# A change to a kernel

A Trainium2 kernel in raw Bass. Each change is traced through the code before it is run; then its result is given, and at the end why.

## The inputs

From the reference program:

~~~python
D_MODEL = 1024
BATCH = 1
SEQ = 512
DEPTH = 1
DEC_BATCH = 1
DEC_SEQ = 256
PAST_LEN = 128
D_MIX = D_MODEL
ATTN_WIDTH = D_MIX // 2
POOL_WIDTH = D_MIX - ATTN_WIDTH
V_HEAD_DIM = 128
MLA_HEADS = ATTN_WIDTH // V_HEAD_DIM
QK_NOPE_DIM = 128
QK_ROPE_DIM = 64
QK_DIM = QK_NOPE_DIM + QK_ROPE_DIM
Q_LORA_RANK = 384
KV_LORA_RANK = 256
ROPE_THETA = 10000.0
Q_BLOCK = 128
POOL_WINDOWS = (2, 4, 8, 16)
N_POOL_GROUPS = len(POOL_WINDOWS)
POOL_CH = POOL_WIDTH // N_POOL_GROUPS
IN_WIDTH = Q_LORA_RANK + KV_LORA_RANK + QK_ROPE_DIM + POOL_WIDTH
N_GROUPS = 4
EXPERTS_PER_GROUP = 8
N_EXPERTS = N_GROUPS * EXPERTS_PER_GROUP
TOP_K = 2
EXPERT_HIDDEN = 256
EPS = 1e-6
kernel_name = "hymba_mla_pool_hmoe_encoder"
_drawn_inputs = setup_inputs
def setup_inputs(seed: int = 0) -> dict:
    key = jax.random.key(seed)
    ks = jax.random.split(key, 22)
    f32 = jnp.float32
    def nrm(k, shape, fan_in):
        return jax.random.normal(k, shape, f32) * (fan_in ** -0.5)
    def gain(k, shape):
        return 1.0 + 0.1 * jax.random.normal(k, shape, f32)
    return {
        "x_prompt": jax.random.normal(ks[0], (BATCH, SEQ, D_MODEL), f32),
        "x_sample": jax.random.normal(ks[1], (DEC_BATCH, DEC_SEQ, D_MODEL), f32),
        "g_attn_norm": gain(ks[2], (DEPTH, D_MODEL)),
        "w_in": nrm(ks[3], (DEPTH, D_MODEL, IN_WIDTH), D_MODEL),
        "g_q_lat": gain(ks[4], (DEPTH, Q_LORA_RANK)),
        "g_kv_lat": gain(ks[5], (DEPTH, KV_LORA_RANK)),
        "w_uq": nrm(ks[6], (DEPTH, Q_LORA_RANK, MLA_HEADS * QK_DIM), Q_LORA_RANK),
        "w_ukv": nrm(ks[7], (DEPTH, KV_LORA_RANK, MLA_HEADS * (QK_NOPE_DIM + V_HEAD_DIM)), KV_LORA_RANK),
        "g_q_head": gain(ks[8], (DEPTH, QK_DIM)),
        "g_k_head": gain(ks[9], (DEPTH, QK_DIM)),
        "w_pool": nrm(ks[10], (DEPTH, N_POOL_GROUPS, POOL_CH, POOL_CH), POOL_CH),
        "pool_scale": gain(ks[11], (DEPTH, POOL_WIDTH)),
        "w_out": nrm(ks[12], (DEPTH, D_MIX, D_MODEL), D_MIX),
        "g_ffn_norm": gain(ks[13], (DEPTH, D_MODEL)),
        "w_group_router": nrm(ks[14], (DEPTH, D_MODEL, N_GROUPS), D_MODEL),
        "b_group_router": 0.01 * jax.random.normal(ks[15], (DEPTH, N_GROUPS), f32),
        "w_expert_router": nrm(ks[16], (DEPTH, D_MODEL, N_EXPERTS), D_MODEL),
        "b_expert_router": 0.01 * jax.random.normal(ks[17], (DEPTH, N_EXPERTS), f32),
        "w_gate": nrm(ks[18], (DEPTH, N_EXPERTS, D_MODEL, EXPERT_HIDDEN), D_MODEL),
        "w_up": nrm(ks[19], (DEPTH, N_EXPERTS, D_MODEL, EXPERT_HIDDEN), D_MODEL),
        "w_down": nrm(ks[20], (DEPTH, N_EXPERTS, EXPERT_HIDDEN, D_MODEL), EXPERT_HIDDEN),
    }
def setup_inputs(seed=0):
    import zlib
    import numpy as np
    out = dict(_drawn_inputs(seed))
    spreads = {}
    factors = {'g_q_lat': 3.152,
     'g_q_head': 3.731,
     'g_k_head': 3.481,
     'b_group_router': 46.914,
     'b_expert_router': 4.928}
    for name, (base, spread) in spreads.items():
        noise = np.random.default_rng([zlib.crc32(name.encode()), seed]).standard_normal(out[name].shape)
        drawn = base * np.exp(spread * noise) if base else spread * noise
        out[name] = __import__('jax').numpy.asarray(drawn.astype(out[name].dtype))
    for name, factor in factors.items():
        out[name] = (out[name] * factor).astype(out[name].dtype)
    return out
~~~

## The kernel

This version passes the check below. Parts that the changes do not touch are left out, as marked.

~~~python
from contextlib import ExitStack
import numpy as np
import concourse.bass as bass
from concourse import mybir
from concourse.alu_op_type import AluOpType as ALU
F32 = mybir.dt.float32
F32R = mybir.dt.float32r
BF16 = mybir.dt.bfloat16
I32 = mybir.dt.int32
U32 = mybir.dt.uint32
ACT = mybir.ActivationFunctionType
AX = mybir.AxisListType
P = 128
D = 1024
KD = D // P
SEQS = (512, 256)
T = sum(SEQS)
NT = T // P
FIRST = (0, SEQS[0] // P)
TILES = tuple(s // P for s in SEQS)
H = 4
DN, DR, DV = 128, 64, 128
DQK = DN + DR
RQ, RKV = 384, 256
KQ, KKV = RQ // P, RKV // P
NU = 512
NG, GC = 4, 128
IN_W = RQ + RKV + DR + NU
WINDOWS = (2, 4, 8, 16)
HALO = max(WINDOWS) // 2
BANDW = P + 2 * HALO
EG, EPG = 4, 8
E = EG * EPG
FH = 256
LANE = 64
PAIRS = E // 2
PASSES = T // LANE
BLOCK = 2 * LANE * PAIRS
ROW = D + E
EPS = 1e-6
SCALE = float(DQK) ** -0.5
BIG = 1e30
C_ID, C_LTRI, C_COS, C_SIN = 0, P, 2 * P, 2 * P + 4 * DR
C_IOTA = C_SIN + 4 * DR
C_EBASE = C_IOTA + E
C_W = C_EBASE + E
# ... lines 47 to 78 left out
def build(nc, a, out):
    table = nc.dram_tensor("token_rows", [T + P, ROW], F32, kind="Internal").ap()
    slot_table = nc.dram_tensor("slot_tokens", [PASSES * BLOCK, 1], I32, kind="Internal").ap()
    ctx = ExitStack()
    with ctx:
        def sem(name):
            return ctx.enter_context(nc.semaphore(name))
        def region(size, *groups):
            got = []
            for group in groups:
                with ExitStack() as one:
                    used = 0
                    for name, shape, dt in group:
                        got.append(one.enter_context(nc.sbuf_tensor(name, shape, dt)))
                        used += (int(np.prod(shape[1:])) * (2 if dt == BF16 else 4) + 31) // 32 * 32
                    assert used <= size, (group[0][0], used, size)
            hold = group[0][0] + "_region"
            ctx.enter_context(nc.sbuf_tensor(hold, [P, size // 4], F32))
            return got
# ... lines 98 to 105 left out
        ATT_FLOATS = 12 * 512 + 2 * T + NG * 3 * BANDW + NG * GC + 16
        W_BYTES = 2 * (2 * KD * FH + 2 * D) * 4
        (w1, w_in_lo, w_uq_lo, q_x, w_out_lo, o_lo, w_out_raw0) = region(
            W_BYTES,
            [("expert_w1", [P, 2, 3, 2 * D], F32)],
            [("w_in_lo", [P, KD, IN_W], F32R), ("w_uq_lo", [P, KQ, H * DQK], F32R), ("q_x", [P, H, DR], F32)],
            [("w_out_lo", [P, KD, D], F32R), ("o_lo", [P, H, T], F32R), ("w_out_raw0", [P, D], F32)])
        (qT, kT, w_in_hi, w_in_raw0, w_uq_raw, o_hi, pool_hi, w_out_hi, pool_lo0, w2, xT, s_act, hid, hT) = region(
            2 * H * T * 4 + KD * IN_W * 4,
            [("qT", [P, H, T], F32), ("kT", [P, H, T], F32), ("w_in_hi", [P, KD, IN_W], F32R)],
            [("w_in_raw0", [P, KD, RQ], F32), ("w_uq_raw", [P, KQ, H * DQK], F32)],
            [("o_hi", [P, H, T], F32R), ("pool_hi", [P, NG, T], F32R), ("w_out_hi", [P, KD, D], F32R),
             ("pool_lo0", [P, 2, T], F32R)],
            [("expert_w2", [P, 2, 3, 2 * D], F32), ("xT", [P, 2, KD, P], F32), ("s_act", [P, 2, FH], F32),
# ... lines 120 to 131 left out
        (w_uq_hi, w_ukv, x_sb, xn, aT_hi, aT_lo, cn, cT_hi, cT_lo, cT_kv, junk, q_n, q_r, k_n, k_raw, k_r, rope_t, rope_k, rope_tab, stats,
         p_sb, pT, dT, band, w_pool, a_stat, w_out_raw1, w_out_raw2, _, pool_lo2, w0) = region(
# ... lines 134 to 146 left out
            [("expert_w0", [P, 2, 3, 2 * D], F32)])
        w_out_raw = (w_out_raw0, w_out_raw1, w_out_raw2)
        pool_lo = (pool_lo0, pool_lo2)
        weights = (w0, w1, w2)
        w_in_raw = (w_in_raw0, w_in_raw1, w_in_raw2)
        W_CUTS = (0, RQ, RQ + RKV + DR, IN_W)
        g_rope = q_x
        ps = ctx.enter_context(nc.psum_tensor("ps", [P, 8, 512], F32))
# ... lines 155 to 162 left out
        w_out_in = [sem(f"w_out_in{b}") for b in range(3)]
        w_out_hi_done, w_out_lo_done = sem("w_out_hi_done"), sem("w_out_lo_done")
        x_res_in, g_ffn_in = sem("x_res_in"), sem("g_ffn_in")
        part_in = [sem(f"weights_part{n}_in") for n in range(6)]
# ... lines 167 to 175 left out
        k_sq, k_ss, k_ms, k_eps, k_rstd, v_done = (sem(n) for n in ("k_sq", "k_ss", "k_ms", "k_eps", "k_rstd", "v_done"))
        qn_done, qx_done, kn_done, rope_step, qr_done, kr_done = (
            sem(n) for n in ("qn_done", "qx_done", "kn_done", "rope_step", "qr_done", "kr_done"))
        qn_tr, kn_tr, r_tr, qT_done, kT_done, rT_done = (
            sem(n) for n in ("qn_tr", "kn_tr", "r_tr", "qT_done", "kT_done", "rT_done"))
# ... lines 181 to 193 left out
            def __init__(self, prefix, o):
                self.o = o
                self.gathered = [sem(f"{prefix}gathered{b}") for b in range(3 if o == 0 else 1)]
                self.x_tr, self.x_act, self.x_dve = sem(prefix + "x_tr"), sem(prefix + "x_act"), sem(prefix + "x_dve")
                self.gu_mm, self.silu_done = sem(prefix + "gu_mm"), sem(prefix + "silu_done")
                self.gate_done, self.hid_done = sem(prefix + "gate_done"), sem(prefix + "hid_done")
                self.h_tr, self.hT_done, self.y_mm = sem(prefix + "h_tr"), sem(prefix + "hT_done"), sem(prefix + "y_mm")
                self.y_act, self.y_dve, self.added = sem(prefix + "y_act"), sem(prefix + "y_dve"), sem(prefix + "added")
# ... lines 202 to 204 left out
        def w_gu(b, lane, k, g):
            return weights[b][:, lane, g, k * FH:(k + 1) * FH]
        def w_dn(b, lane, k, n):
            return weights[b][:, lane, 2, k * D + n * 512:k * D + (n + 1) * 512]
        units = [(s, hp, qt) for hp in range(2) for s in range(2) for qt in range(TILES[s])]
        last_of_head = [m for m, (s, hp, qt) in enumerate(units) if qt == TILES[s] - 1]
        def x_dram(i):
            s = 0 if i < FIRST[1] else 1
            r = (i - FIRST[s]) * P
            return a["x_prompt" if s == 0 else "x_sample"][0, r:r + P, :]
        def load_pair(sp, j, b, parts=range(6)):
            for n in parts:
                what, lane = n // 2, n % 2
                if n >= 3:
                    sp.wait_ge(part_in[n - 3], 16 * (j + 1))
                elif not (isinstance(j, int) and j == 0):
                    sp.wait_ge(part_in[n + 3], 16 * j)
                name, k = ("w_gate", "w_up", "w_down")[what], 2 if what == 2 else KD
                src = a[name][0, bass.ds(PAIRS * lane + j, 1)].rearrange("e (p k) f -> p (e k f)", k=k)
                sp.dma_start(weights[b][:, lane, what, :], src).then_inc(part_in[n], 16)
        def pe_y_free(pe, j):
            if isinstance(j, int) and j == 0:
                return
            pe.wait_ge(main.y_act, j)
            pe.wait_ge(main.y_dve, j)
        def run_pairs(eng, pair):
            for b in range(3):
                pair(b, 0, b, False)
            with eng.Fori(1, PAIRS // 3) as i:
                for b in range(3):
                    pair(3 * i + b, i, b, False)
            pair(PAIRS - 1, PAIRS // 3, 0, True)
        def passes_counter(eng):
            before = eng.alloc_register("more_before")
            eng.reg_mov(before, 0)
            def run(j, again):
                todo = eng.value_load(counts_i[0:1, 3, bass.ds(j, 1)], min_val=0, max_val=PASSES - 1)
                with eng.If(todo > 0):
                    with eng.Fori(1, todo + 1) as p:
                        n = eng.snap(before)
                        again(n, p)
                        eng.reg_add(before, before, 1)
            return run
        def y_free(eng, q, n):
            if q is over:
                if not (isinstance(n, int) and n == 0):
                    eng.wait_ge(over.added, 16 * n)
            elif not (isinstance(n, int) and n < 3):
                eng.wait_ge(main.added, 16 * (n - 2))
        def pT_copy(eng, m, u):
            s, hp, qt = units[m]
            eng.wait_ge(p_tr, 2 * m + u + 1)
            g = sum(1 for x in last_of_head if x < m)
            if g >= 1:
                eng.wait_ge(pv_done, 2 * g)
            dst = pT[:, u, 0:TILES[s], qt * P:(qt + 1) * P]
            src = ps[:, 4 + u, 0:SEQS[s]].rearrange("p (c t) -> p c t", c=TILES[s])
            if u == 0:
                eng.activation(dst, src, ACT.Copy).then_inc(pT_act, 1)
            else:
                eng.tensor_copy(dst, src).then_inc(pT_dve, 1)
        def o_place(m):
            s, hp, qt = units[m]
            return slice(FIRST[s] * P, FIRST[s] * P + SEQS[s]), SEQS[s], 2 * hp
        def o_copy(eng, m, u):
            eng.wait_ge(pv_done, 2 * last_of_head.index(m) + u + 1)
            place, n, h = o_place(m)
            if u == 0:
                eng.activation(o_hi[:, h, place], ps[:, 6, 0:n], ACT.Copy).then_inc(o_act, 1)
            else:
                eng.tensor_copy(o_hi[:, h + 1, place], ps[:, 7, 0:n]).then_inc(o_dve, 1)
        def o_split(dve, m):
            g = last_of_head.index(m)
            place, n, h = o_place(m)
            for u, high_done in ((1, o_dve), (0, o_act)):
                dve.wait_ge(high_done, g + 1)
                dve.tensor_tensor(o_lo[:, h + u, place], ps[:, 6 + u, 0:n], o_hi[:, h + u, place].bitcast(F32),
                                  ALU.subtract).then_inc(o_lo_done, 1)
        N_GAINS = 14
        block = ctx.enter_context(nc.Block())
        @block.sync
        def _(sp):
            sp.dma_start(x_sb[:, :], x_dram(0)).then_inc(x_in, 16)
            sp.dma_start(consts[:, :], a["consts"]).then_inc(consts_in, 16)
            with nc.allow_non_contiguous_dma(reason="128 short rows"):
                sp.dma_start(g_attn[:, :], a["g_attn_norm"][0].rearrange("(p k) -> p k", k=KD)).then_inc(g_attn_in, 16)
            w_in_d = a["w_in"][0].rearrange("(p k) n -> p k n", k=KD)
            def load_w_in(n):
                sp.dma_start(w_in_raw[n][:, :, :], w_in_d[:, :, W_CUTS[n]:W_CUTS[n + 1]]).then_inc(w_in_in[n], 16)
            load_w_in(0)
            gains = [
                (g_lat[:, 0:KQ], a["g_q_lat"][0].rearrange("(p k) -> p k", k=KQ)),
                (g_lat[:, KQ:], a["g_kv_lat"][0].rearrange("(p k) -> p k", k=KKV)),
                (g_nope[:, 0:1], a["g_q_head"][0, 0:DN].rearrange("(p k) -> p k", k=1)),
                (g_nope[:, 1:2], a["g_k_head"][0, 0:DN].rearrange("(p k) -> p k", k=1)),
                (g_pool[:, :], a["pool_scale"][0].rearrange("(g p) -> p g", p=P)),
                (tok_ids[:, :], a["tokens"]),
                (w_router[:, :, 0:EG], a["w_group_router"][0].rearrange("(p k) n -> p k n", k=KD)),
                (w_router[:, :, EG:], a["w_expert_router"][0].rearrange("(p k) n -> p k n", k=KD)),
            ]
            half = DR // 2
            for n, name in enumerate(("g_q_head", "g_k_head")):
                g = a[name][0:1, DN:DQK]
                gains += [(g_rope[:, 2 * n, :], g.partition_broadcast(P)),
                          (g_rope[:, 2 * n + 1, 0:half], g[:, half:DR].partition_broadcast(P)),
                          (g_rope[:, 2 * n + 1, half:DR], g[:, 0:half].partition_broadcast(P))]
            with nc.allow_non_contiguous_dma(reason="a few hundred short rows"):
                for dst, src in gains:
                    sp.dma_start(dst, src).then_inc(gains_in, 16)
            assert len(gains) == N_GAINS
            load_w_in(1)
            sp.wait_ge(xn_done, 1)
            sp.dma_start(x_sb[:, :], x_dram(1)).then_inc(x_in, 16)
            load_w_in(2)
            sp.dma_start(w_uq_raw[:, :, :], a["w_uq"][0].rearrange("(p k) n -> p k n", k=KQ)).then_inc(w_up_in, 16)
            sp.dma_start(w_ukv[:, :, :], a["w_ukv"][0].rearrange("(p k) n -> p k n", k=KKV)).then_inc(w_up_in, 16)
            sp.dma_start(slot_table.rearrange("(a b) c -> a (b c)", a=P),
                         a["slots"].rearrange("(a b) c -> a (b c)", a=P)).then_inc(setup_dram, 16)
            sp.dma_start(table[T:T + P, :], a["zeros"]).then_inc(setup_dram, 16)
            sp.dma_start(out[T:T + P, :], a["zeros"][:, 0:D]).then_inc(setup_dram, 16)
            for i in range(2, NT):
                sp.wait_ge(xn_done, i)
                sp.dma_start(x_sb[:, :], x_dram(i)).then_inc(x_in, 16)
            sp.wait_ge(kv_mm, NT)
            sp.wait_ge(r_tr, NT)
            sp.wait_ge(qT_done, NT)
            sp.wait_ge(kT_done, NT)
            sp.wait_ge(rT_done, NT)
            sp.wait_ge(v_done, NT)
            sp.dma_start(band[:, :, :, :], a["band"].rearrange("p (g k c) -> p g k c", g=NG, k=3)).then_inc(pool_in, 16)
            sp.dma_start(w_pool[:, :, :], a["w_pool"][0].rearrange("g c d -> c g d")).then_inc(pool_in, 16)
            sp.wait_ge(q_mm, NT)
            sp.wait_ge(qr_done, NT)
            for k in range(KD):
                if k >= 3:
                    sp.wait_ge(w_out_lo_done, k - 2)
                sp.dma_start(w_out_raw[k % 3][:, :], a["w_out"][0, k * P:(k + 1) * P, :]).then_inc(w_out_in[k % 3], 16)
            sp.wait_ge(d_mm, NG)
            sp.dma_start(x_res[:, :], x_dram(0)).then_inc(x_res_in, 16)
            sp.dma_start(g_ffn[:, :], a["g_ffn_norm"].partition_broadcast(P)).then_inc(g_ffn_in, 16)
            sp.dma_start(r_bias[:, 0:EG], a["b_group_router"].partition_broadcast(P)).then_inc(g_ffn_in, 16)
            sp.dma_start(r_bias[:, EG:], a["b_expert_router"].partition_broadcast(P)).then_inc(g_ffn_in, 16)
            sp.wait_ge(mix_mm, NG)
            sp.wait_ge(dT_done, 2 * NG)
            load_pair(sp, 0, 0)
            def store_rows(i):
                sp.wait_ge(gates_done, i + 1)
                sp.dma_start(table[i * P:(i + 1) * P, :], rows[:, i % 2, :]).then_inc(rows_stored, 16)
            for i in range(NT):
                sp.wait_ge(h_done, 2 * (i + 1))
                sp.dma_start(out[i * P:(i + 1) * P, :], h_sb[:, i % 2, :]).then_inc(h_stored, 16)
                if i + 1 < NT:
                    sp.dma_start(x_res[:, :], x_dram(i + 1)).then_inc(x_res_in, 16)
                else:
                    load_pair(sp, 1, 1, range(3))
                if i >= 1:
                    store_rows(i - 1)
            load_pair(sp, 1, 1, range(3, 4))
            store_rows(NT - 1)
            sp.wait_ge(slots_stored, 2 * NT * 16)
            sp.wait_ge(counts_done, 1)
            sp.dma_start(idx_all[:, 0:PAIRS], slot_table[0:BLOCK, :].rearrange("(s j) c -> s (j c)", j=PAIRS)).then_inc(idx_in, 16)
            sp.dma_start(idx_more[:, :], slot_table[BLOCK:2 * BLOCK, :].rearrange("(s j) c -> s (j c)", j=PAIRS)).then_inc(idx_rest_in, 16)
            with nc.allow_non_contiguous_dma(reason="128 indices"):
                sp.dma_start(idx_all[:, PAIRS:], a["slots"][0:BLOCK, :].rearrange("(s j) c -> s (j c)", j=PAIRS)[:, 0:1]).then_inc(idx_rest_in, 16)
            sp.wait_ge(main.gathered[0], 16)
            load_pair(sp, 1, 1, range(4, 6))
            load_pair(sp, 2, 2)
            more = sp.alloc_register("more_total")
            sp.reg_mov(more, 0)
            def refill(j, b):
                todo = sp.value_load(counts_i[0:1, 3, bass.ds(j - 3, 1)], min_val=0, max_val=PASSES - 1)
                sp.reg_add(more, more, todo)
                passes = sp.snap(more)
                def used(kind):
                    sp.wait_ge(kind(main), j - 2)
                    sp.wait_ge(kind(over), passes)
                    sp.sem_inc(refill_go, 1)
                used(lambda q: q.gu_mm)
                load_pair(sp, j, b, range(4))
                used(lambda q: q.y_mm)
                load_pair(sp, j, b, range(4, 6))
            with sp.Fori(1, PAIRS // 3) as i:
                for b in range(3):
                    refill(3 * i + b, b)
            refill(PAIRS - 1, 0)
        @block.tensor
        def _(pe):
            def x_transposes(i):
                pe.wait_ge(xn_done, i + 1)
                if i >= 1:
                    pe.wait_ge(aT_full, 2 * i)
                if i == 0:
                    pe.wait_ge(consts_in, 16)
                for k in range(KD):
                    mm = pe.transpose(ps[:, k // 4, (k % 4) * P:(k % 4 + 1) * P], xn[:, k, :], ident)
                    if k % 4 == 3:
                        mm.then_inc(x_tr, 1)
            def split_product(dst, ks, l_hi, l_lo, r_hi, r_lo, first=True, last=True):
                for k in ks:
                    pe.matmul(dst, l_hi(k), r_hi(k), start=(first and k == ks[0]), stop=False)
                    pe.matmul(dst, l_hi(k), r_lo(k), start=False, stop=False)
                    mm = pe.matmul(dst, l_lo(k), r_hi(k), start=False, stop=(last and k == ks[-1]))
                return mm
            def project(i, n, bank, done):
                lo, hi = W_CUTS[n], W_CUTS[n + 1]
                dst = ps[:, bank, 0:hi - lo]
                if i == 0:
                    pe.wait_ge(w_in_in[n], 16)
                    for k in range(KD):
                        mm = pe.matmul(dst, aT0[:, k, :], w_in_raw[n][:, k, :], start=(k == 0), stop=(k == KD - 1))
                else:
                    pe.wait_ge(w_lo_done, n + 1)
                    mm = split_product(dst, range(KD), lambda k: aT_hi[:, k, :], lambda k: aT_lo[:, k, :],
                                       lambda k: w_in_hi[:, k, lo:hi], lambda k: w_in_lo[:, k, lo:hi])
                mm.then_inc(done, 1)
            def head_transposes(i, src, ready, done):
                pe.wait_ge(ready, i + 1)
                for h in range(H):
                    mm = pe.transpose(ps[:, 7, h * P:(h + 1) * P], src[:, h, :], ident)
                mm.then_inc(done, 1)
            def rope_transposes(i):
                pe.wait_ge(qr_done, i + 1)
                pe.wait_ge(kr_done, i + 1)
                pe.wait_ge(kT_done, i + 1)
                for n, src in enumerate((q_r, k_r)):
                    flat = src[:, :, :].rearrange("t h r -> t (h r)")
                    for hp in range(2):
                        mm = pe.transpose(ps[:, 7, (2 * n + hp) * P:(2 * n + hp + 1) * P], flat[:, hp * P:(hp + 1) * P], ident)
                mm.then_inc(r_tr, 1)
# ... lines 435 to 516 left out
            def p_transposes(m):
                s, hp, qt = units[m]
                if m >= 1:
                    pe.wait_ge(pT_act, m)
                    pe.wait_ge(pT_dve, m)
                for u in range(2):
                    pe.wait_ge(p_done, 2 * m + u + 1)
                    for c in range(TILES[s]):
                        mm = pe.transpose(ps[:, 4 + u, c * P:(c + 1) * P], p_sb[:, (2 * m + u) % 4, c * P:(c + 1) * P], ident)
                    mm.then_inc(p_tr, 1)
            def attend(m):
                s, hp, qt = units[m]
                g = last_of_head.index(m)
                pe.wait_ge(pT_act, m + 1)
                pe.wait_ge(pT_dve, m + 1)
# ... lines 532 to 552 left out
            def mix(g):
                pe.wait_ge(dT_done, 2 * (g + 1))
                if g == 0:
                    pe.wait_ge(o_lo_done, 2 * len(last_of_head))
                if g >= 2:
                    pe.wait_ge(mix_done, 4 * (g - 1))
                for s in range(2):
                    mm = pe.matmul(ps[:, 4 + 2 * (g % 2) + s, 0:SEQS[s]], w_pool[:, g, :],
                                   dT[:, g % 2, FIRST[s] * P:FIRST[s] * P + SEQS[s]], start=True, stop=True)
                mm.then_inc(mix_mm, 1)
            for m in range(len(units)):
                if m + 1 < len(units):
                    scores(m + 1)
                if m - 1 in last_of_head:
                    attend(m - 1)
                if m + 1 == len(units):
# ... lines 569 to 575 left out
            for g in range(NG):
                mix(g)
                if g + 2 < NG:
                    windows(g + 2)
            pe.wait_ge(w_out_lo_done, KD)
            pe.wait_ge(bf_set, 2)
            def out_half(i, n):
# ... lines 583 to 586 left out
                split_product(dst, range(H), lambda k: o_hi[:, k, t], lambda k: o_lo[:, k, t],
                              lambda k: w_out_hi[:, k, c], lambda k: w_out_lo[:, k, c], last=False)
                if i == 0:
                    pe.wait_ge(mix_done, 4 * NG)
                mm = split_product(dst, range(H, KD), lambda k: pool_hi[:, k - H, t],
                                   lambda k: pool_lo[(k - H) // 2][:, (k - H) % 2, t],
                                   lambda k: w_out_hi[:, k, c], lambda k: w_out_lo[:, k, c], first=False)
                mm.then_inc(o_mm, 1)
            def row_transposes(i):
                pe.wait_ge(a2_done, i + 1)
                if i >= 1:
                    pe.wait_ge(a2T_done, 2 * i)
                for k in range(KD):
                    mm = pe.transpose(ps[:, 4 + k // 4, (k % 4) * P:(k % 4 + 1) * P], rows[:, i % 2, k * P:(k + 1) * P], ident)
                mm.then_inc(a2_tr, 1)
            def logits(i):
                pe.wait_ge(a2T_done, 2 * (i + 1))
                if i >= 1:
                    pe.wait_ge(lg_bias, i)
                for k in range(KD):
                    mm = pe.matmul(ps[:, 7, 0:EG + E], a2T[:, k, :], w_router[:, k, :], start=(k == 0), stop=(k == KD - 1))
                mm.then_inc(lg_mm, 1)
            def ranks(i):
                pe.wait_ge(mask_done, i + 1)
                if i >= 1:
                    pe.wait_ge(pos_done, i)
                pe.matmul(ps[:, 6, 128:128 + E], ones_bf, m_sum[:, 0, :], start=True, stop=False)
                pe.matmul(ps[:, 6, 128:128 + E], ltri_bf, m_sum[:, 1, :], start=False, stop=True).then_inc(rank_mm, 1)
# ... lines 615 to 630 left out
            def gather_transposes(q, src, landed, uses):
                pe.wait_ge(landed, 16 * uses)
                banks = 0 if q is main else 6
                for k in range(KD):
                    mm = pe.transpose(ps[:, banks + k // 4, (k % 4) * P:(k % 4 + 1) * P], src[:, k * P:(k + 1) * P], ident)
                mm.then_inc(q.x_tr, 1)
# ... lines 637 to 649 left out
            def hidden_transposes(q, n):
                pe.wait_ge(q.hid_done, n + 1)
                for k in range(2):
                    mm = pe.transpose(ps[:, 3, k * P:(k + 1) * P], hid[:, q.o, k, :], ident)
                mm.then_inc(q.h_tr, 1)
            def down(q, b, n):
                pe.wait_ge(q.hT_done, n + 1)
                for half in range(2):
                    for k in range(2):
                        for lane in range(2):
                            r = slice(lane * LANE, (lane + 1) * LANE)
                            mm = pe.matmul(ps[r, 4 + half, :], hT[:, q.o, k, r], w_dn(b, lane, k, half),
                                           start=(k == 0), stop=(k == 1))
                mm.then_inc(q.y_mm, 1)
# ... lines 664 to 674 left out
                def again(n, p):
                    gather_transposes(over, more_rows[:, :], over.gathered[0], n + 1)
                    gate_up(over, b, n)
                    hidden_transposes(over, n)
                    pe.wait_ge(main.y_act, j + 1)
                    pe.wait_ge(main.y_dve, j + 1)
                    down(over, b, n)
                    pe.wait_ge(over.y_act, n + 1)
                    pe.wait_ge(over.y_dve, n + 1)
# ... lines 684 to 687 left out
        def _(act):
# ... lines 689 to 699 left out
            def heads_out(i, col, dst, tr, done):
                act.wait_ge(tr, i + 1)
                act.activation(dst[:, :, i * P:(i + 1) * P], ps[:, 7, :].rearrange("p (h t) -> p h t", h=H), ACT.Copy,
                               scale=g_nope[:, col:col + 1]).then_inc(done, 1)
            def round_weights(n):
                if n < 3:
                    act.wait_ge(w_in_in[n], 16)
                    src, dst = w_in_raw[n][:, :, :], w_in_hi[:, :, W_CUTS[n]:W_CUTS[n + 1]]
                else:
                    act.wait_ge(w_up_in, 32)
                    src, dst = w_uq_raw[:, :, :], w_uq_hi[:, :, :]
                act.activation(dst, src, ACT.Copy).then_inc(w_hi_done, 1)
# ... lines 712 to 769 left out
            for m, (s, hp, qt) in enumerate(units):
# ... lines 771 to 778 left out
                if m >= 1:
                    pT_copy(act, m - 1, 0)
                if m - 1 in last_of_head:
                    o_copy(act, m - 1, 0)
                if 1 <= m <= KD:
                    k = m - 1
                    act.wait_ge(w_out_in[k % 3], 16 * (k // 3 + 1))
                    act.activation(w_out_hi[:, k, :], w_out_raw[k % 3][:, :], ACT.Copy).then_inc(w_out_hi_done, 1)
            pT_copy(act, len(units) - 1, 0)
            o_copy(act, len(units) - 1, 0)
            for g in range(NG):
                act.wait_ge(d_mm, g + 1)
# ... lines 791 to 795 left out
            def route_exps(i):
                act.wait_ge(neg_g, i + 1)
                if i >= 1:
                    act.wait_ge(gates_done, i)
                act.activation(route_f[:, 160:164], route_f[:, 128:132], ACT.Exp, bias=route_f[:, 176:177],
                               accum_out=route_f[:, 177:178]).then_inc(g_exp, 1)
                act.wait_ge(e_diff, i + 1)
                act.activation(route_f[:, 179:180], route_f[:, 178:179], ACT.Exp).then_inc(e_exp, 1)
# ... lines 804 to 818 left out
            def x_copy(q, n):
                act.wait_ge(q.x_tr, n + 1)
                bank = 0 if q is main else 6
                act.activation(xT[:, q.o, 0:4, :], ps[:, bank, :].rearrange("p (k t) -> p k t", k=4), ACT.Copy).then_inc(q.x_act, 1)
            def silu(q, n):
                act.wait_ge(q.gu_mm, n + 1)
                act.activation(s_act[:, q.o, :], ps[:, 2, 0:FH], ACT.Silu).then_inc(q.silu_done, 1)
            def y_copy(q, n, buf):
                act.wait_ge(q.y_mm, n + 1)
                y_free(act, q, n)
                act.activation(y_sb[:, buf, 0:512], ps[:, 4, :], ACT.Copy).then_inc(q.y_act, 1)
            more_passes = passes_counter(act)
            def pair(j, i, b, last):
                silu(main, j)
                if not last:
                    x_copy(main, j + 1)
                y_copy(main, j, b)
                def again(n, p):
                    x_copy(over, n)
                    silu(over, n)
                    y_copy(over, n, 3)
                more_passes(j, again)
# ... lines 841 to 843 left out
        def _(dve):
            steps = {"rope": 0, "route": 0}
            def link(kind, signal, ins):
                steps[kind] += 1
                ins.then_inc(signal, 1)
                dve.wait_ge(signal, steps[kind])
# ... lines 850 to 853 left out
            def aT_copy(i):
# ... lines 855 to 860 left out
                if i >= 1:
# ... lines 862 to 864 left out
                    dve.wait_ge(aT_hi_done, i)
                    dve.tensor_tensor(aT_lo[:, :, :], xn[:, :, :], aT_hi[:, :, :].bitcast(F32), ALU.subtract).then_inc(aT_done, 1)
            def cT_copy(i):
                dve.wait_ge(c_tr, i + 1)
# ... lines 869 to 876 left out
                if i >= 1:
                    dve.wait_ge(cT_hi_done, i)
                    dve.tensor_tensor(cT_lo[:, :, :], cn[:, 0:KQ, :], cT_hi[:, :, :].bitcast(F32), ALU.subtract).then_inc(cT_done, 1)
                else:
                    kv.then_inc(cT_done, 1)
            def split_weights(n):
                dve.wait_ge(w_hi_done, n + 1)
                if n < 3:
                    c = slice(W_CUTS[n], W_CUTS[n + 1])
                    raw, hi, lo = w_in_raw[n][:, :, :], w_in_hi[:, :, c], w_in_lo[:, :, c]
                else:
                    raw, hi, lo = w_uq_raw[:, :, :], w_uq_hi[:, :, :], w_uq_lo[:, :, :]
                dve.tensor_tensor(lo, raw, hi.bitcast(F32), ALU.subtract).then_inc(w_lo_done, 1)
            def rotate(x, o, n, pt, heads, done):
                half = DR // 2
# ... lines 892 to 908 left out
            for i in range(NT):
                pt = i - FIRST[0 if i < FIRST[1] else 1]
                if i == 0:
                    split_weights(1)
                cT_copy(i)
                if i + 1 < NT:
                    aT_copy(i + 1)
                if i == 0:
                    split_weights(2)
                if i >= 1:
                    dve.wait_ge(r_tr, i)
                    dve.tensor_copy(rT[:, :, (i - 1) * P:i * P], ps[:, 7, :].rearrange("p (n t) -> p n t", n=4)).then_inc(rT_done, 1)
                dve.wait_ge(q_sq, i + 1)
                if i >= 1:
                    dve.wait_ge(q_ms, i)
                dve.tensor_reduce(stats[:, 12:16], junk[:, 0:H * DQK].rearrange("t (h w) -> t h w", h=H), AX.X, ALU.add).then_inc(q_ss, 1)
                dve.wait_ge(q_rstd, i + 1)
                if i >= 1:
                    dve.wait_ge(qn_tr, i)
                    dve.wait_ge(qr_done, i)
                r = stats[:, 20:24].rearrange("t (b h) -> t b h", b=2).unsqueeze(3)
                q = ps[:, 2:4, 0:384].rearrange("t b (h w) -> t b h w", h=2)
                dve.tensor_tensor(q_x[:, :, :].rearrange("t (b h) w -> t b h w", b=2), q[:, :, :, DN:],
                                  r.to_broadcast([P, 2, 2, DR]), ALU.mult).then_inc(qx_done, 1)
                dve.tensor_tensor(q_n[:, :, :].rearrange("t (b h) w -> t b h w", b=2), q[:, :, :, 0:DN],
                                  r.to_broadcast([P, 2, 2, DN]), ALU.mult).then_inc(qn_done, 1)
                dve.wait_ge(k_sq, i + 1)
                if i >= 1:
                    dve.wait_ge(k_rstd, i)
                dve.tensor_reduce(stats[:, 28:32], junk[:, 0:H * DN].rearrange("t (h w) -> t h w", h=H), AX.X, ALU.add).then_inc(k_ss, 1)
                dve.wait_ge(qn_done, i + 1)
                rotate(q_x[:, :, :], q_r[:, :, :], 0, pt, H, qr_done).then_inc(qr_done, 1)
                dve.wait_ge(k_rstd, i + 1)
                dve.wait_ge(v_done, i + 1)
                if i >= 1:
                    dve.wait_ge(kn_tr, i)
                r = stats[:, 40:44]
                kv = ps[:, 5:7, :].rearrange("t b (h w) -> t b h w", h=2)
                dve.tensor_tensor(k_n[:, :, :].rearrange("t (b h) w -> t b h w", b=2), kv[:, :, :, 0:DN],
                                  r.rearrange("t (b h) -> t b h", b=2).unsqueeze(3).to_broadcast([P, 2, 2, DN]),
                                  ALU.mult).then_inc(kn_done, 1)
                dve.wait_ge(qr_done, i + 1)
                dve.wait_ge(k_raw_done, i + 1)
                link("rope", rope_step, rotate(k_raw[:, :].unsqueeze(1), rope_k[:, :].unsqueeze(1), 1, pt, 1, None))
                dve.tensor_tensor(k_r[:, :, :], rope_k[:, :].unsqueeze(1).to_broadcast([P, H, DR]),
                                  r.unsqueeze(2).to_broadcast([P, H, DR]), ALU.mult).then_inc(kr_done, 1)
                if i == 0:
                    split_weights(3)
            dve.wait_ge(r_tr, NT)
            dve.tensor_copy(rT[:, :, (NT - 1) * P:], ps[:, 7, :].rearrange("p (n t) -> p n t", n=4)).then_inc(rT_done, 1)
            dve.wait_ge(kr_done, NT)
            for m, (s, hp, qt) in enumerate(units):
                n = SEQS[s]
                for u in range(2):
                    w = 2 * m + u
                    st = a_stat[:, w % 4]
                    dve.wait_ge(s_ready, w + 1)
                    if w >= 4:
                        dve.wait_ge(exp_done, w - 3)
                        dve.wait_ge(p_done, w - 3)
                    dve.reduce_max(st[:, 0:1], ps[:, 2 * (m % 2) + u, 0:n], AX.X).then_inc(row_max, 1)
                    dve.wait_ge(row_max, w + 1)
                    dve.tensor_scalar(st[:, 1:2], st[:, 0:1], -SCALE, None, ALU.mult).then_inc(neg_max, 1)
                if m >= 1:
                    pT_copy(dve, m - 1, 1)
                for u in range(2):
                    w = 2 * m + u
                    st = a_stat[:, w % 4]
                    dve.wait_ge(exp_done, w + 1)
                    dve.reciprocal(st[:, 3:4], st[:, 2:3]).then_inc(recip_done, 1)
                    dve.wait_ge(recip_done, w + 1)
                    dve.tensor_scalar(p_sb[:, w % 4, 0:n], p_sb[:, w % 4, 0:n], st[:, 3:4], None, ALU.mult).then_inc(p_done, 1)
                if m - 1 in last_of_head:
                    o_copy(dve, m - 1, 1)
                    o_split(dve, m - 1)
                if 2 <= m <= KD + 1:
                    k = m - 2
                    dve.wait_ge(w_out_hi_done, k + 1)
                    dve.tensor_tensor(w_out_lo[:, k, :], w_out_raw[k % 3][:, :], w_out_hi[:, k, :].bitcast(F32),
                                      ALU.subtract).then_inc(w_out_lo_done, 1)
            pT_copy(dve, len(units) - 1, 1)
            o_copy(dve, len(units) - 1, 1)
            o_split(dve, len(units) - 1)
            for g in range(NG):
                dve.wait_ge(mix_mm, g + 1)
                for s in range(2):
                    dve.tensor_scalar(pool_hi[:, g, FIRST[s] * P:FIRST[s] * P + SEQS[s]], ps[:, 4 + 2 * (g % 2) + s, 0:SEQS[s]],
                                      g_pool[:, g:g + 1], None, ALU.mult).then_inc(mix_done, 1)
                for s in range(2):
                    place = slice(FIRST[s] * P, FIRST[s] * P + SEQS[s])
                    dve.wait_ge(mix_done, 4 * g + s + 1)
                    dve.scalar_tensor_tensor(out=pool_lo[g // 2][:, g % 2, place], in0=ps[:, 4 + 2 * (g % 2) + s, 0:SEQS[s]],
                                             scalar=g_pool[:, g:g + 1], in1=pool_hi[:, g, place].bitcast(F32),
                                             op0=ALU.mult, op1=ALU.subtract).then_inc(mix_done, 1)
            RF = route_f
            dve.wait_ge(d_mm, NG)
            dve.memset(RF[:, 128:136], -3e38).then_inc(bf_set, 1)
            dve.wait_ge(g_ffn_in, 48)
            def residual(i):
                dve.wait_ge(x_res_in, 16 * (i + 1))
                if i >= 2:
                    dve.wait_ge(h_stored, 16 * (i - 1))
                    dve.wait_ge(a2_done, i - 1)
                    dve.wait_ge(h_sq, i - 1)
                for n in range(2):
                    dve.wait_ge(o_mm, 2 * i + n + 1)
                    dve.tensor_tensor(h_sb[:, i % 2, n * 512:(n + 1) * 512], ps[:, 2 * (i % 2) + n, :], x_res[:, n * 512:(n + 1) * 512],
                                      ALU.add).then_inc(h_done, 1)
            def second_norm(i):
                dve.wait_ge(h_rstd, i + 1)
                if i >= 2:
                    dve.wait_ge(rows_stored, 16 * (i - 1))
                    dve.wait_ge(a2_tr, i - 1)
                dve.scalar_tensor_tensor(out=rows[:, i % 2, 0:D].rearrange("t (k p) -> t p k", k=KD),
                                         in0=h_sb[:, i % 2, :].rearrange("t (p k) -> t p k", k=KD), scalar=route_f[:, 402:403],
                                         in1=g_ffn[:, :].rearrange("t (p k) -> t p k", k=KD), op0=ALU.mult, op1=ALU.mult).then_inc(a2_done, 1)
            def route(i):
                def step(ins):
                    link("route", route_step, ins)
                dve.wait_ge(lg_mm, i + 1)
                if i >= 1:
                    dve.wait_ge(g_exp, i)
                if i == 0:
                    dve.wait_ge(bf_set, 4)
                step(dve.tensor_tensor(RF[:, 128:128 + EG], ps[:, 7, 0:EG], r_bias[:, 0:EG], ALU.add))
                dve.tensor_tensor(RF[:, 0:E], ps[:, 7, EG:EG + E], r_bias[:, EG:], ALU.add).then_inc(lg_bias, 1)
                step(dve.max(RF[:, 136:144], RF[:, 128:136]))
                dve.tensor_scalar(RF[:, 176:177], RF[:, 136:137], -1.0, None, ALU.mult).then_inc(neg_g, 1)
                step(dve.max_index(route_u[:, 0:8], RF[:, 136:144], RF[:, 128:136]))
                dve.wait_ge(lg_bias, i + 1)
                step(dve.tensor_copy(RF[:, 180:181], route_u[:, 0:1]))
                step(dve.tensor_scalar(RF[:, 168:172], iota[:, 0:EG], RF[:, 180:181], -BIG, ALU.not_equal, ALU.mult))
                step(dve.tensor_tensor(RF[:, 192:192 + E].rearrange("t (g e) -> t g e", g=EG),
                                       RF[:, 0:E].rearrange("t (g e) -> t g e", g=EG),
                                       RF[:, 168:172].unsqueeze(2).to_broadcast([P, EG, EPG]), ALU.add))
                step(dve.max(RF[:, 144:152], RF[:, 192:192 + E]))
                dve.tensor_tensor(RF[:, 178:179], RF[:, 145:146], RF[:, 144:145], ALU.subtract).then_inc(e_diff, 1)
                step(dve.max_index(route_u[:, 8:16], RF[:, 144:152], RF[:, 192:192 + E]))
                step(dve.tensor_copy(RF[:, 182:184], route_u[:, 8:10]))
                if i >= 1:
                    dve.wait_ge(rank_mm, i)
                    dve.wait_ge(pos_done, i)
                dve.tensor_scalar(RF[:, 224:224 + E], iota, RF[:, 182:183], None, ALU.is_equal)
                step(dve.tensor_scalar(RF[:, 256:256 + E], iota, RF[:, 183:184], None, ALU.is_equal))
                dve.tensor_tensor(m_sum[:, 1, :], RF[:, 224:224 + E], RF[:, 256:256 + E], ALU.add).then_inc(mask_done, 1)
            def route_weights(i):
                def step(ins):
                    link("route", route_step, ins)
                dve.wait_ge(e_exp, i + 1)
                dve.wait_ge(g_exp, i + 1)
# ... lines 1059 to 1065 left out
                def step(ins):
                    link("route", route_step, ins)
# ... lines 1068 to 1106 left out
            def x_copy(q, n):
                dve.wait_ge(q.x_tr, n + 1)
                bank = 1 if q is main else 7
                dve.tensor_copy(xT[:, q.o, 4:8, :], ps[:, bank, :].rearrange("p (k t) -> p k t", k=4)).then_inc(q.x_dve, 1)
            def gates(q, src, j, n, g):
                for lane in range(2):
                    r = slice(lane * LANE, (lane + 1) * LANE)
                    dve.tensor_copy(gate[r, g:g + 1], src[r, bass.ds(j + D + PAIRS * lane, 1)]).then_inc(q.gate_done, 1)
            def hidden(q, n, g):
                dve.wait_ge(q.silu_done, n + 1)
                dve.wait_ge(q.gate_done, 2 * (n + 1))
                dve.scalar_tensor_tensor(out=hid[:, q.o, :, :].rearrange("t k p -> t p k"),
                                         in0=s_act[:, q.o, :].rearrange("t (p k) -> t p k", k=2), scalar=gate[:, g:g + 1],
                                         in1=ps[:, 2, FH:2 * FH].rearrange("t (p k) -> t p k", k=2),
                                         op0=ALU.mult, op1=ALU.mult).then_inc(q.hid_done, 1)
            def hT_copy(q, n):
                dve.wait_ge(q.h_tr, n + 1)
                dve.tensor_copy(hT[:, q.o, :, :], ps[:, 3, 0:FH].rearrange("p (k t) -> p k t", k=2)).then_inc(q.hT_done, 1)
            def y_copy(q, n, buf):
                dve.wait_ge(q.y_mm, n + 1)
                y_free(dve, q, n)
                dve.tensor_copy(y_sb[:, buf, 512:1024], ps[:, 5, :]).then_inc(q.y_dve, 1)
            more_passes = passes_counter(dve)
            def pair(j, i, b, last):
                hidden(main, j, b)
                if not last:
                    nb = (b + 1) % 3
                    dve.wait_ge(main.gathered[nb], 16 * (i + 1 if b < 2 else i + 2))
                    gates(main, g_rows[:, nb, :], j + 1, j + 1, nb)
                    x_copy(main, j + 1)
                hT_copy(main, j)
                y_copy(main, j, b)
                def again(n, p):
                    dve.wait_ge(over.gathered[0], 16 * (n + 1))
                    gates(over, more_rows[:, :], j, n, 3)
                    x_copy(over, n)
                    hidden(over, n, 3)
                    hT_copy(over, n)
                    y_copy(over, n, 3)
                more_passes(j, again)
            dve.wait_ge(main.gathered[0], 16)
            gates(main, g_rows[:, 0, :], 0, 0, 0)
            x_copy(main, 0)
            run_pairs(dve, pair)
        @block.gpsimd
        def _(pool):
            pool.memset(neg_half[:, :], -0.5).then_inc(neg_half_set, 1)
            pool.wait_ge(neg_half_set, 1)
            S = stats
            def x_part(i):
                pool.wait_ge(x_sq, i + 1)
                pool.tensor_scalar(S[:, 1:2], S[:, 0:1], 1.0 / D, EPS, ALU.mult, ALU.add).then_inc(x_ms, 1)
                pool.wait_ge(x_ms, i + 1)
                if i >= 1:
                    pool.wait_ge(xn_done, i)
                pool.tensor_tensor(S[:, 2:3], S[:, 1:2], neg_half[:, 0:1], ALU.pow).then_inc(x_rstd, 1)
            x_part(0)
            for i in range(NT):
                if i + 1 < NT:
                    x_part(i + 1)
                pool.wait_ge(c_sq, 3 * (i + 1))
                pool.tensor_scalar(S[:, 10:11], S[:, 4:5], 1.0 / RQ, EPS, ALU.mult, ALU.add).then_inc(c_ms, 1)
                pool.tensor_scalar(S[:, 11:12], S[:, 5:6], 1.0 / RKV, EPS, ALU.mult, ALU.add).then_inc(c_ms, 1)
                pool.wait_ge(c_ms, 2 * (i + 1))
                if i >= 1:
                    pool.wait_ge(cn_done, 2 * i)
                pool.tensor_tensor(S[:, 8:10], S[:, 10:12], neg_half[:, 0:2], ALU.pow).then_inc(c_rstd, 1)
                pool.wait_ge(q_ss, i + 1)
                pool.tensor_scalar(S[:, 16:20], S[:, 12:16], 1.0 / DQK, EPS, ALU.mult, ALU.add).then_inc(q_ms, 1)
                pool.wait_ge(q_ms, i + 1)
                if i >= 1:
                    pool.wait_ge(qn_done, i)
                pool.tensor_tensor(S[:, 20:24], S[:, 16:20], neg_half[:, 0:4], ALU.pow).then_inc(q_rstd, 1)
                pool.wait_ge(k_ss, i + 1)
                pool.tensor_scalar(S[:, 32:36], S[:, 28:32], S[:, 6:7], 1.0 / DQK, ALU.add, ALU.mult).then_inc(k_ms, 1)
                pool.wait_ge(k_ms, i + 1)
                pool.tensor_scalar(S[:, 36:40], S[:, 32:36], EPS, None, ALU.add).then_inc(k_eps, 1)
                pool.wait_ge(k_eps, i + 1)
                if i >= 1:
                    pool.wait_ge(kr_done, i)
                pool.tensor_tensor(S[:, 40:44], S[:, 36:40], neg_half[:, 0:4], ALU.pow).then_inc(k_rstd, 1)
            pool.wait_ge(setup_dram, 48)
            def fill_slots(i):
                pool.wait_ge(pos_done, i + 1)
                for c in range(2):
                    pool.indirect_dma_start(
                        out=slot_table, out_offset=bass.IndirectOffsetOnAxis(ap=idx_pos[:, i, c:c + 1], axis=0),
                        in_=tok_ids[:, i:i + 1], in_offset=None).then_inc(slots_stored, 16)
            for i in range(NT):
                pool.wait_ge(h_sq, i + 1)
                pool.tensor_scalar(route_f[:, 401:402], route_f[:, 400:401], 1.0 / D, EPS, ALU.mult, ALU.add).then_inc(h_ms, 1)
                pool.wait_ge(h_ms, i + 1)
                if i >= 1:
                    pool.wait_ge(a2_done, i)
                pool.tensor_tensor(route_f[:, 402:403], route_f[:, 401:402], neg_half[:, 0:1], ALU.pow).then_inc(h_rstd, 1)
                if i >= 2:
                    fill_slots(i - 2)
            fill_slots(NT - 2)
            fill_slots(NT - 1)
            pool.wait_ge(idx_in, 16)
            pool.wait_ge(rows_stored, 16 * NT)
            pool.wait_ge(h_stored, 16 * NT)
            pool.wait_ge(counts_done, 1)
            def gather(dst, idx, done):
                pool.indirect_dma_start(out=dst, out_offset=None, in_=table,
                                        in_offset=bass.IndirectOffsetOnAxis(ap=idx, axis=0)).then_inc(done, 16)
            def ready(*waits):
                for signal, value in waits:
                    pool.wait_ge(signal, value)
                pool.sem_inc(dma_go, 1)
            def set_idx(col, j):
                pool.tensor_copy(idx_now[:, col:col + 1], idx_all[:, bass.ds(j, 1)]).then_inc(idx_set, 1)
            def gather_pair(j, b, count):
                set_idx(b, j)
                ready((idx_set, count))
                gather(g_rows[:, b, :], idx_now[:, b:b + 1], main.gathered[b])
            def add_rows(q, n, buf, idx):
                pool.indirect_dma_start(out=out, out_offset=bass.IndirectOffsetOnAxis(ap=idx, axis=0),
                                        in_=y_sb[:, buf, :], in_offset=None, compute_op=ALU.add).then_inc(q.added, 16)
            def more_gather(j, p):
                src = slot_table.rearrange("(a s j) c -> a s (j c)", s=2 * LANE, j=PAIRS)
                with nc.allow_non_contiguous_dma(reason="128 indices"):
                    pool.dma_start(idx_now[:, 6:7], src[bass.ds(p, 1), :, bass.ds(j, 1)].rearrange("a s c -> (a s) c")).then_inc(over_idx_in, 16)
                m = pool.snap(loaded)
                ready((over_idx_in, 16 * (m + 1)))
                pool.reg_add(loaded, loaded, 1)
                gather(more_rows[:, :], idx_now[:, 6:7], over.gathered[0])
            def first_more_gather(j):
                todo = pool.value_load(counts_i[0:1, 3, bass.ds(j, 1)], min_val=0, max_val=PASSES - 1)
                with pool.If(todo > 0):
                    pool.tensor_copy(idx_now[:, 6:7], idx_more[:, bass.ds(j, 1)]).then_inc(more_set, 1)
                    m = pool.snap(firsts)
                    ready((more_set, m + 1))
                    pool.reg_add(firsts, firsts, 1)
                    gather(more_rows[:, :], idx_now[:, 6:7], over.gathered[0])
            def more_add(j, n):
                ready((over.y_act, n + 1), (over.y_dve, n + 1), (main.added, 16 * (j + 1)))
                add_rows(over, n, 3, idx_now[:, 6:7])
                pool.wait_ge(over.added, 16 * (n + 1))
            before, loaded, firsts = (pool.alloc_register(n) for n in ("more_before", "more_loaded", "more_firsts"))
            for r in (before, loaded, firsts):
                pool.reg_mov(r, 0)
            def pair(j, i, b, last):
                if not last:
                    if not (isinstance(j, int) and j == 0):
                        pool.wait_ge(main.x_tr, j)
                        pool.wait_ge(main.gate_done, 2 * j)
                    gather_pair(j + 2, (b + 2) % 3, 2 * j + 3)
                set_idx(3 + b, j)
                waits = [(idx_set, add_count(j)), (main.y_act, j + 1), (main.y_dve, j + 1)]
                if not (isinstance(j, int) and j == 0):
                    waits.append((main.added, 16 * j))
# ... lines 1259 to 1272 left out
            def add_count(j):
                return 2 * PAIRS + 1 if isinstance(j, int) and j == PAIRS - 1 else 2 * j + 4
# ... lines 1275 to 1281 left out
_INS = ["x_prompt", "x_sample", "g_attn_norm", "w_in", "g_q_lat", "g_kv_lat", "w_uq", "w_ukv", "g_q_head", "g_k_head",
        "w_pool", "pool_scale", "w_out", "g_ffn_norm", "w_group_router", "b_group_router", "w_expert_router",
        "b_expert_router", "w_gate", "w_up", "w_down"]
def kernel(**inputs):
# ... lines 1286 to 1291 left out
    for name, x in named.items():
        x = np.ascontiguousarray(x)
        arrays[f"in_{name}"] = x
        args[name] = nc.dram_tensor(f"in_{name}", x.shape, mybir.dt.from_np(x.dtype), kind="ExternalInput").ap()
    out = nc.dram_tensor("out", [T + P, D], F32, kind="ExternalOutput").ap()
# ... lines 1297 to 1301 left out
~~~

## The check

Each version is built for the chip and then run in the instruction-level simulator with its race detector on. The run must end, and the outputs must be finite and agree with the reference within bounds. A version can fail by a data race, a semaphore race, a deadlock, NaN or inf, wrong values, a read of memory that it has not written, or a refusal by the build. The simulator fills memory that was never written with NaN and refuses most reads of bytes that still belong to an earlier tile.

## Change 1, to the kernel above

~~~diff
--- before.py
+++ after.py
@@ -346,6 +346,7 @@
             sp.dma_start(r_bias[:, EG:], a["b_expert_router"].partition_broadcast(P)).then_inc(g_ffn_in, 16)
             sp.wait_ge(mix_mm, NG)
             sp.wait_ge(dT_done, 2 * NG)
+            sp.wait_ge(w_out_lo_done, KD)
             load_pair(sp, 0, 0)
             def store_rows(i):
                 sp.wait_ge(gates_done, i + 1)
@@ -978,14 +979,9 @@
                     dve.reciprocal(st[:, 3:4], st[:, 2:3]).then_inc(recip_done, 1)
                     dve.wait_ge(recip_done, w + 1)
                     dve.tensor_scalar(p_sb[:, w % 4, 0:n], p_sb[:, w % 4, 0:n], st[:, 3:4], None, ALU.mult).then_inc(p_done, 1)
-                if m - 1 in last_of_head:
-                    o_copy(dve, m - 1, 1)
-                    o_split(dve, m - 1)
-                if 2 <= m <= KD + 1:
-                    k = m - 2
-                    dve.wait_ge(w_out_hi_done, k + 1)
-                    dve.tensor_tensor(w_out_lo[:, k, :], w_out_raw[k % 3][:, :], w_out_hi[:, k, :].bitcast(F32),
-                                      ALU.subtract).then_inc(w_out_lo_done, 1)
+                if m - 2 in last_of_head:
+                    o_copy(dve, m - 2, 1)
+                    o_split(dve, m - 2)
             pT_copy(dve, len(units) - 1, 1)
             o_copy(dve, len(units) - 1, 1)
             o_split(dve, len(units) - 1)
@@ -1185,6 +1181,11 @@
                 if i >= 1:
                     pool.wait_ge(kr_done, i)
                 pool.tensor_tensor(S[:, 40:44], S[:, 36:40], neg_half[:, 0:4], ALU.pow).then_inc(k_rstd, 1)
+            pool.wait_ge(qr_done, NT)
+            for k in range(KD):
+                pool.wait_ge(w_out_hi_done, k + 1)
+                pool.tensor_tensor(w_out_lo[:, k, :], w_out_raw[k % 3][:, :], w_out_hi[:, k, :].bitcast(F32),
+                                   ALU.subtract).then_inc(w_out_lo_done, 1)
             pool.wait_ge(setup_dram, 48)
             def fill_slots(i):
                 pool.wait_ge(pos_done, i + 1)
~~~

### Trace

1. Hunks in order.
 - SP adds `sp.wait_ge(w_out_lo_done, KD)` before `load_pair(sp, 0, 0)`, touching buffer `w0`.
 - DVE drops the eight `w_out_lo` subtractions and their `w_out_hi_done` waits. It moves `o_copy`/`o_split` from `m - 1` to `m - 2`, touching PSUM banks 6 and 7, `o_hi`, `o_lo`, `o_dve` and `o_lo_done`.
 - GpSimd gains `pool.wait_ge(qr_done, NT)` and eight subtractions. They read `w_out_raw[k % 3]` and `w_out_hi`, write `w_out_lo`, and raise `w_out_lo_done`.

2. Is every head group still copied? `units` has 12 entries: 0–3, 4–5, 6–9 and 10–11. So `last_of_head = [3, 5, 9, 11]`. With `m - 2` the copies fall at m = 5, 7 and 11, for units 3, 5 and 9. Unit 11 is handled by the unchanged lines after the loop. `o_copy` takes its index from the unit passed in, so the `o_dve` order 1..4 and the `o_lo_done` order 1..8 are kept.

3. Can the delay let PE overwrite banks 6/7 before DVE reads them? Part of `attend` is left out, so any wait there is not counted. The printed part has `pe.wait_ge(pT_dve, m + 1)`.
 - For `attend(5)`, `pT_dve >= 6` comes from `pT_copy(dve, 5, 1)`, issued at DVE m = 6. `o_split(dve, 3)` is issued at m = 5, ahead of it.
 - For `attend(9)`, the copy of unit 9 is at m = 10, after `o_split(5)` at m = 7.
 - For `attend(11)`, the copy comes after the loop, after `o_split(9)` at m = 11.

 The Trainium skill's PSUM page calls the VectorE queue strict FIFO, so the sixth, tenth and twelfth `pT_dve` increments follow those reads. Bank 6 is shared with ScalarE, and `dve.wait_ge(high_done, g + 1)` on `o_act` still separates them.

4. Can the moved copy deadlock? At DVE m = 5, `o_copy` waits for `pv_done >= 2`. `attend(3)` supplies it at PE m = 4, and needs `pT_dve >= 4`, given by `pT_copy(3)` at DVE m = 4. At m = 11 the wait is `pv_done >= 6`, from `attend(9)` at PE m = 10, which needs `pT_copy(9)` at DVE m = 10. `o_split(9)` wants `o_act >= 3`, from ScalarE at its m = 10. If `attend(5)` needs `o_lo_done >= 2`, DVE gives that at m = 5, before anything that waits on `attend(5)`: DVE's own wait `pv_done >= 4` is first met in `pT_copy(6)` at m = 7. No cycle.

5. Does the GpSimd loop form a cycle with SP and ScalarE? First trips: SP loads raw 0, 1 and 2 without waiting. ScalarE at m = 1 rounds k = 0 and raises `w_out_hi_done` to 1; GpSimd subtracts, giving `w_out_lo_done` = 1. SP's k = 3 waits for `k - 2 = 1` and refills buffer 0; ScalarE takes k = 3 at m = 4 with `w_out_in[0] >= 32`. Last: SP k = 7 waits for 5, so k = 4, the previous user of buffer 1, is done. ScalarE takes k = 7 at m = 8; GpSimd waits for 8 and raises the count to 8. GpSimd enters the loop after its last `k_rstd`, which needs nothing from attention; `qr_done` reaches NT from DVE's tile loop. The later `setup_dram` and `h_sq` waits stand behind the loop, and SP issues the `setup_dram` transfers early. The chain moves forward.

6. Do the reads see landed data? The raw DMA increments `w_out_in`, ScalarE waits for its full multiple of 16, and ScalarE's completion raises `w_out_hi_done`, which GpSimd waits for. So both `w_out_raw[k % 3]` and `w_out_hi[:, k, :]` are written first. The refill is held by `w_out_lo_done`, raised by the actual reader. Each semaphore has one incrementing engine, so no two engines can meet a wait in either order.

7. May GpSimd overwrite the old bytes under `w_out_lo`? It takes bytes 0–32768 of its region, over `w_in_lo` (8·1216·4 = 38912). The last readers are the PE projections. ScalarE's loop body is partly left out, yet its write of `w_out_hi` lies over `w_in_hi`, which the same `split_product` calls read. The order that lets ScalarE overwrite the high half therefore also covers the low half, and `w_out_hi_done` passes it to GpSimd. `o_lo` occupies 32768–45056 and `w_out_raw0` 45056–49152, so neither meets `w_out_lo`.

8. What did DVE program order protect that is gone now? First `w0`: it overlays the group with `w_out_raw1` and `w_out_raw2`. The old path reached SP through DVE's queue; the added `w_out_lo_done, KD` wait closes it for the new reader.

9. A second candidate is `pool_lo2`, written by DVE for g = 2 and 3 without any wait on GpSimd. Could it lie over raw 1 or 2? The layout lines are left out. `w0` (49152 bytes) is loaded before `out_half` has read `pool_lo2` for all tiles, so in the passing kernel `pool_lo2` must lie clear of those bytes. `ATT_FLOATS` = 6144 + 1536 + 1728 + 512 + 16 = 9936 floats, 39744 bytes, matches p_sb through `a_stat`. Raws 1 and 2 follow to 47936, inside `w0`'s range, and the placeholder before `pool_lo2` fits padding up to 49152. On that reading they do not overlap; nothing printed contradicts it. `pool_lo0` is in the other region, past `w_out_hi`.

10. Who reads `w_out_lo`? `out_half` follows `pe.wait_ge(w_out_lo_done, KD)`, unchanged. `w1` overwrites that region after `h_done` reaches 2·NT, which follows `o_mm`. Both orders hold.

11. Is the operand set legal on GpSimd? All three are in SBUF, [128, 1024], starting at partition 0; no PSUM operand appears. The output is float32r, as on DVE, with the high half bitcast to F32. The skill lists `TENSOR_TENSOR` on GpSimd with fp32 compute; it does not say that a float32r output is refused. The value is the same difference. Consecutive trips write disjoint slices and read nothing GpSimd wrote, so the warning about Q7 cores not being ordered against each other does not bite. The port shared with DVE costs time only.

12. Weighing: no cycle, no unguarded refill and no missing writer was found. The riskiest new access is GpSimd's read of `w_out_raw1`/`w_out_raw2` against the later `w0` load, closed by `sp.wait_ge(w_out_lo_done, KD)`. What remains doubtful is the unseen placement of `pool_lo2` and the float32r output on GpSimd. The forecast is a pass.

Verdict before the run: it passes the check (chance of passing: 80 in 100).

### Result

The version passed the check.

## Why change 1 passed

A near version failed with a data race:

~~~text
RaceCondition: Single-core race (core 0)
WRITE(expert_w0) without proper synchronization with prior op READ(w_out_raw1) which is Pool instruction #74, but this WRITE is only synchronized with Pool instructions through #71. The current op is SDMA packets on HWDGE queue of SP (qSPDynamicHW) engines 0,1,2,3,4,5,6,7,8,9,10,11,12,13,14,15 (#47 on engine 0).
Prior Instruction I-5511 :  PL TensorTensor wait:S[w_out_hi_done]>=8 out=[dt.float32r@w_out_lo_set+7168:[[8192, 128], [1, 1024]]] in=[dt.float32@w_out_raw1_set:[[1024, 128], [1, 1024]], dt.float32@w_out_hi_set+7168:[[8192, 128], [1, 1024]]] op=AluOpType.subtract  update:S[w_out_lo_done]++1
[cut]
~~~

From that version to this one:

~~~diff
--- before.py
+++ after.py
@@ -347,4 +347,5 @@
             sp.wait_ge(mix_mm, NG)
             sp.wait_ge(dT_done, 2 * NG)
+            sp.wait_ge(w_out_lo_done, KD)
             load_pair(sp, 0, 0)
             def store_rows(i):
~~~

The break was easiest at the reuse of `w_out_raw1` and `w_out_raw2`, whose bytes `expert_w0` takes over. In the kernel before the change, DVE read them. PE's `pe.wait_ge(o_lo_done, 2 * len(last_of_head))` before the first `mix` needs the last `o_split`, which DVE issues after all eight subtractions. So `sp.wait_ge(mix_mm, NG)` also covered those reads. Once GpSimd reads them, that path says nothing about GpSimd's queue.

`sp.wait_ge(w_out_lo_done, KD)` closes this: the eighth increment comes from the last subtraction.

The near version lacks only that line. Its message names the write of `expert_w0` against Pool #74, a read of `w_out_raw1`. That instruction waits for `w_out_hi_done` at 8 and writes `w_out_lo` at 7168 = 7·1024, so k = 7 and 7 % 3 = 1. "Only synchronized with Pool instructions through #71" fits k = 4, which is all that SP's last refill wait, `k - 2` = 5 at k = 7, had covered. By the same count the k = 5 read of `w_out_raw2` was likely open too; the message does not name it.

The rule, as the message's case shows it: a DMA write over bytes that another engine reads needs a wait, direct or through other engines, that covers that engine's actual last reader. The message itself names that reader's engine, Pool; the code shows why the older waits stop short of it.

The trace in hindsight. The forecast was right, for the right cause. Step 8 decided it: it found that `w0` overlays `w_out_raw1` and `w_out_raw2` and that the added wait covers the new reader. It left the old path unnamed beyond "DVE's queue"; that path ran through `o_lo_done` and `mix_mm`.

The recounts agree: heads end at 3, 5, 9, 11; refills wait for 1 at k = 3 and 5 at k = 7; `W_BYTES` is 49152; `ATT_FLOATS` is 9936.

Step 9 rested on left-out layout lines and a guess about padding; steps 3, 4 and 7 rested partly on left-out loops. The pass settles, for the builder and simulator, step 11's float32r output on GpSimd and step 9's doubt about `pool_lo2`. A chip run is not run.

To carry over. When the reads of a buffer move to another engine, find each later DMA that reuses those bytes and check that its waits cover the new reader's last instruction, since a wait that reached the old engine's queue, or a refill wait that stops some trips early, does not.
